# A change to a kernel

A Trainium2 kernel in raw Bass. Each change is traced through the code before it is run; then its result is given, and at the end why.

## The inputs

From the reference program:

~~~python
D_MODEL = 1024
BATCH = 1
SEQ = 1024
DEPTH = 1
DEC_BATCH = 8
DEC_SEQ = 8
PAST_LEN = 512
PAGE_SIZE = 128
DA_HEADS = 4
DA_HD = 64
DA_VD = 2 * DA_HD
DA_WIDTH = DA_HEADS * DA_VD
DA_QK = DA_HEADS * 2 * DA_HD
RW_HEADS = 8
RW_HD = 64
RW_WIDTH = RW_HEADS * RW_HD
RW_W_RANK = 64
RW_A_RANK = 64
RW_G_RANK = 128
RW_PROJ = 3 * RW_WIDTH + RW_W_RANK + RW_A_RANK + RW_G_RANK
RW_GN_EPS = 64e-5
MIX_WIDTH = DA_WIDTH + RW_WIDTH
IN_PROJ = 2 * DA_QK + DA_WIDTH + RW_PROJ
PEER_HEADS = 8
PEER_NKEYS = 128
PEER_EXPERTS = PEER_NKEYS * PEER_NKEYS
PEER_KD = 128
PEER_TOPK = 16
PEER_CHUNK = 128
ROPE_THETA = 10000.0
Q_BLOCK = 128
NORM_EPS = 1e-6
NEG_INF = -1e30
kernel_name = 'hybrid_diffattn_rwkv7_peer_step'
~~~

The reference program's inputs, by name, type and shape:

~~~text
x_prompt: float32 [1, 1024, 1024]
x_sample: float32 [8, 8, 1024]
cache_k: float32 [1, 40, 128, 4, 128]
cache_v: float32 [1, 40, 128, 4, 128]
state_wkv: float32 [1, 8, 8, 64, 64]
state_shift: float32 [1, 8, 1792]
page_table: int32 [8, 4]
attn_norm: float32 [1, 1024]
w_in: float32 [1, 1024, 3328]
w_out: float32 [1, 1024, 1024]
da_lambda_q1: float32 [1, 64]
da_lambda_k1: float32 [1, 64]
da_lambda_q2: float32 [1, 64]
da_lambda_k2: float32 [1, 64]
da_subln: float32 [1, 128]
rw_mu: float32 [1, 1792]
rw_w0: float32 [1, 512]
rw_w_up: float32 [1, 64, 512]
rw_a0: float32 [1, 512]
rw_a_up: float32 [1, 64, 512]
rw_g_up: float32 [1, 128, 512]
rw_k_k: float32 [1, 512]
rw_k_a: float32 [1, 512]
rw_r_k: float32 [1, 8, 64]
rw_ln_w: float32 [1, 512]
rw_ln_b: float32 [1, 512]
ffn_norm: float32 [1, 1024]
peer_wq: float32 [1, 1024, 2048]
peer_sub_keys: float32 [1, 8, 2, 128, 128]
peer_u: float32 [1, 16384, 1024]
peer_v: float32 [1, 16384, 1024]
final_norm: float32 [1024]
~~~

## The kernel

This version passes the check below. Parts that the changes do not touch are left out, as marked.

~~~python
from contextlib import ExitStack
import numpy as np
import concourse.bass as bass
from concourse import mybir
F32 = mybir.dt.float32
U32 = mybir.dt.uint32
I32 = mybir.dt.int32
ALU = mybir.AluOpType
ACT = mybir.ActivationFunctionType
AX_X = mybir.AxisListType.X
P = 128
D = 1024
KD = D // P
SEQ = 1024
PT = SEQ // P
NT = PT + 1
# ... lines 17 to 22 left out
H = 4
HD = 64
VD = 128
QK = H * 2 * HD
RH = 8
# ... lines 28 to 30 left out
IN = 2 * QK + H * VD + RP
# ... lines 32 to 36 left out
PH = 8
NK = 128
# ... lines 39 to 41 left out
    def __init__(self, eng, sem, start=0, carrier=None, first=0):
        self.eng, self.sem, self.n, self.carrier = eng, sem, start + first, carrier
# ... lines 44 to 49 left out
class Mem:
    def __init__(self, nc, ctx, tag):
        self.nc, self.ctx, self.tag, self.sems = nc, ctx, tag, []
    def sb(self, name, shape, dt=F32):
        return self.ctx.enter_context(self.nc.sbuf_tensor(f"{self.tag}_{name}", shape, dt))
    def ps(self, name, shape, dt=F32):
        return self.ctx.enter_context(self.nc.psum_tensor(f"{self.tag}_{name}", shape, dt))
    def sem(self, name, from_zero=False):
        sem = self.nc.alloc_semaphore(f"{self.tag}_{name}")
        if not from_zero:
            self.sems.append(sem)
        return sem
    def prime(self):
        engines = (self.nc.sync, self.nc.gpsimd, self.nc.tensor, self.nc.scalar, self.nc.vector)
        for n, s in enumerate(self.sems):
            engines[n % 5].sem_inc(s, ONE)
        self.nc.all_engine_barrier()
# ... lines 67 to 78 left out
LAST = NT - 1
NBUF = 8
NZ = 4
QW = 2 * NK
# ... lines 83 to 87 left out
LEVELS = 6
SLEVELS = 3
KEYS = PAST + ST
IG = 512
NG = (IN + IG - 1) // IG
NQ, NV = 2 * QK // IG, (2 * QK + H * VD) // IG
CW = 2 * QW
NC = PH * QW // CW
MOST = 4
NU = NG * NT
PASSES = ((0,), (1, 2, 3, 4), (5, 6, 7, 8))
UNITS = tuple((t, n) for tiles in PASSES for n in range(NG) for t in tiles)
def turns_after(g):
    t, n = UNITS[g]
    if g < NG - 1:
        return [(g // 2 + 1, g % 2)]
# ... lines 104 to 134 stand in the diff
        return arg[1] - arg[0]
    if stage == "at":
# ... lines 137 to 145 stand in the diff
    spent, at = [0.0] * len(streams), [0] * len(streams)
    order = []
# ... lines 148 to 154 left out
    for t, items in enumerate(DURING):
        costs = costs_of(items)
# ... lines 157 to 167 left out
    return P if t < LAST else SROWS
# ... lines 169 to 175 stand in the diff
    LO_TANH, LO_READY, KK_SQUARED, LO_COPIED, KK_ROOT, G_COPIED, ZA_TANH, LW_READY, E_READY = range(1, 1 + NA)
# ... lines 177 to 183 left out
    def run(slot, stage):
# ... lines 185 to 195 left out
        for n in range(TOTAL):
# ... lines 197 to 200 left out
            if t < LAST:
                for _ in range(plan[n]):
                    next(front)
                for _ in range(topk_pulls(t, k)):
                    next(choice)
        if next(front, "end") != "end":
# ... lines 207 to 213 stand in the diff
        return UNITS.index((t, NG - 1))
    def rotated_of(units):
        return sum(1 for _, n in UNITS[:units] if n < NQ)
    def copied_of(units):
        return sum(1 for _, n in UNITS[:units] if n >= NQ)
    def cols_of(n):
        return min(IG, IN - n * IG)
    hn_rows = nc.dram_tensor("scratch_hn_rows", (ROWS, D), F32, kind="Internal").ap()
# ... lines 222 to 227 stand in the diff
        st = m.sb("st", [P, 24])
# ... lines 229 to 241 left out
        scores = m.sb("scores", [P, PH, QW])
# ... lines 243 to 284 left out
        hst = m.sb("hst", [P, 4, H])
# ... lines 286 to 299 stand in the diff
        y = m.sb("y", [P, 4, QUART])
        mix = m.sb("mix", [P, D])
        with ExitStack() as early:
# ... lines 303 to 308 stand in the diff
            sstate = e.sb("sstate", [P, NPAIR, SB, RD])
# ... lines 310 to 317 left out
        with ExitStack() as early:
# ... lines 319 to 321 left out
                p = Mem(nc, inner, "tm").sb("p", [P, RP])
# ... lines 323 to 327 left out
            with ExitStack() as inner:
                i_ = Mem(nc, inner, "tm")
                X = i_.sb("X", [P, RH, CH])
                R_ = i_.sb("R", [P, W])
                SA = i_.sb("SA", [P, W])
# ... lines 333 to 340 left out
            qT = e.sb("qT", [P, H, P])
# ... lines 342 to 364 left out
        with ExitStack() as early:
            e = Mem(nc, early, "op")
            op_mT = e.sb("mT", [P, KD, P])
# ... lines 368 to 378 stand in the diff
            g = e.sb("g", [P, W])
# ... lines 380 to 405 left out
        with ExitStack() as early:
            e = Mem(nc, early, "at")
            sprob = e.sb("sprob", [P, KEYS])
# ... lines 409 to 418 stand in the diff
        psO = m.ps("psO", [P, 4, QUART])
        psH = m.ps("psH", [P, 512])
        psW = m.ps("psW", [P, 512])
        B = m.ps("B", [P, 4, 512])
        def sems(tag, names):
            return {n: m.sem(f"{tag}_{n}") for n in names.split()}
# ... lines 425 to 434 left out
        ip = sems("ip", "summed squared scaled turned xT done rotated copied split mu_in shift_in shifted shift_stored zero_in")
        ip_rope_in = [m.sem(f"ip_rope_in{i}") for i in range(MOST)]
# ... lines 437 to 442 stand in the diff
        at = sems("at", """k_in q_in v_in lam_dots lam_exp turned copied scored
            max_ready exp_done A_ready A_turned AT_ready pv_done o_copied o_squared o_sums o_root o_ready
            page_in pidx_ready sconst_in kp_turned kp_copied ATs_done ATs_copied pickw_ready oT_copied""")
        kp_in = [m.sem(f"at_kp_in{i}") for i in range(2)]
        vp_in = [m.sem(f"at_vp_in{i}") for i in range(2)]
# ... lines 448 to 456 stand in the diff
            return [ap[bass.ds(t * P, 32 * n), x * QUART:(x + 1) * QUART].rearrange("(g r) c -> r g c", r=32)
# ... lines 458 to 463 left out
        def _(sp):
            def project_stored(units):
# ... lines 466 to 474 stand in the diff
            def load_rope(t):
                sp.dma_start(ip_rope[:, t % MOST], T["rope"][rows(t), :, :]).then_inc(ip_rope_in[t % MOST], 16)
            def store_unit(g):
# ... lines 478 to 486 left out
                sp.dma_start(T["v_all"][rows(t), :] if n < NV else T["p_all"][rows(t), at_],
                             ip_o[:, g % 2, 0, 0:cn]).then_inc(ip_stored[g % 2], 16)
                if n >= NV:
                    sp.wait_ge(ip["split"], split_of(g + 1))
# ... lines 491 to 496 stand in the diff
# ... lines 497 to 504 left out
                    if 1 <= i <= len(IP):
                        kind, g, q_ = IP[i - 1]
# ... lines 507 to 512 stand in the diff
                            store_unit(g)
# ... lines 514 to 519 stand in the diff
                            if g + 2 < MOST:
                                load_rope(g + 2)
                    if i == IP_FIRST + 2:
                        sp.wait_ge(at["lam_dots"], 1)
                        sp.wait_ge(ip["shift_stored"], 16)
# ... lines 525 to 530 stand in the diff
                if t < LAST:
                    sp.dma_start(p[:], kept_rows[rows(t), :]).then_inc(s["p_in"], 16)
                    sp.dma_start(ps[:], moved_rows[t * P:t * P + P, :]).then_inc(s["p_in"], 16)
                else:
                    sp.dma_start(p[0:R], kept_rows[SEQ:SEQ + R, :]).then_inc(s["p_in"], 16)
                    for b in range(SB):
                        sp.dma_start(ps[b * ST + 1:(b + 1) * ST, :],
                                     moved_rows[1 + SEQ + b * ST:SEQ + (b + 1) * ST, :]).then_inc(s["p_in"], 16)
                    sp.dma_start(ps[0:R:ST, :], moved_shift).then_inc(s["p_in"], 16)
                    for dst, n in ((sstate, "state"), (seq_of, "seq_of"), (seq_row, "seq_row"), (cum, "cum_s"), (tot, "tot_s"),
# ... lines 541 to 555 stand in the diff
# ... lines 556 to 573 left out
            def attend_sample():
# ... lines 575 to 590 left out
                for k in range(5):
# ... lines 592 to 603 stand in the diff
                        if t == LAST:
                            load_w_out(0)
# ... lines 606 to 636 stand in the diff
            def load_hn(t):
                R = rows_of(t)
                sp.wait_ge(op["hn_stored"], 16 * (t + 1))
                if t:
                    sp.wait_ge(f["hnR_done"], 2 * NJ * t)
                sp.dma_start(hn[0:R, :], hn_rows[rows(t, R), :]).then_inc(f["hn_in"], 16)
# ... lines 643 to 657 left out
            def slot(n):
# ... lines 659 to 665 stand in the diff
# ... lines 666 to 677 left out
        def _(pool):
# ... lines 679 to 685 left out
            def constants():
# ... lines 687 to 693 left out
# ... lines 694 to 699 stand in the diff
# ... lines 700 to 707 left out
            def project(part):
                for i in range(*part):
                    if i == 0:
                        pool.wait_ge(set_up, 7)
# ... lines 712 to 718 stand in the diff
# ... lines 719 to 764 left out
        def _(pe):
            pe.wait_ge(first_in, 16 * FIRST_IN)
            def project(part):
                for i in range(*part):
# ... lines 769 to 776 left out
                    if kind == "unit":
                        t, n = UNITS[g]
# ... lines 779 to 795 stand in the diff
# ... lines 796 to 803 left out
            def mix_in_time(t):
                if t == 0:
                    pe.wait_ge(tm_const_in, 16 * TM_CONSTS_IN)
                for t in (t,):
# ... lines 808 to 814 stand in the diff
                                last = nc.tensor.transpose(B[:, 0, n * P:n * P + R], lo[0:R, n * P:(n + 1) * P], ident[0:R, 0:R])
# ... lines 816 to 860 left out
                        if 27 <= k < 47 and lv < NL:
# ... lines 862 to 865 left out
                            if (k - 27) % 4 == 2:
                                pe.wait_ge(s["x_copied"], (LEVELS - 1) * t + lv)
                                for h in range(RH):
                                    for cc in range(G):
# ... lines 870 to 873 left out
# ... lines 874 to 905 stand in the diff
                                    nc.tensor.matmul(B[cp, 1, hc], AK[cp, h, 1, :], v_of(h), start=bool(smp and h % 2),
# ... lines 907 to 913 stand in the diff
# ... lines 914 to 1045 left out
            def project_out(t):
                R = rows_of(t)
                for k in range(OP_STEPS):
# ... lines 1049 to 1055 left out
                    if 6 <= k < 14:
# ... lines 1057 to 1065 stand in the diff
                    if k == 17:
                        pe.wait_ge(op["hn_ready"], t + 1)
                        for n in range(KD):
                            last = nc.tensor.transpose(B[:, n // 4, n % 4 * P:n % 4 * P + R], op_hn[0:R, n * P:(n + 1) * P],
# ... lines 1070 to 1098 stand in the diff
                    if k == TOPK_STEPS - 3:
# ... lines 1100 to 1155 left out
        def _(act):
            act.wait_ge(set_up, 7)
            def project(part):
                for i in range(*part):
                    kind, g, q_ = IP[i - 1] if 1 <= i <= len(IP) else ("end", 0, 0)
                    if kind == "turn" and q_ == 1:
# ... lines 1162 to 1165 left out
                        nc.scalar.activation(ip_r[:, 1, g:g + 1], ip_r[:, 0, g:g + 1], ACT.Sqrt, bias=eps[:, 0:1],
                                             scale=1.0 / D).then_inc(ip["squared"], 1)
                    if kind == "unit" and q_ == 1 and UNITS[g][1] >= NQ:
                        t, n = UNITS[g]
# ... lines 1170 to 1187 stand in the diff
                            nc.scalar.activation(lo[0:R, 64:128], ps[0:R, 3 * W + 64:3 * W + 128], ACT.Copy)
# ... lines 1189 to 1220 left out
                        if k in (20, 21):
                            for n in ((0, 1) if k == 20 else (2, 3)):
                                dst = (qrT, bkT)[n // 2][:, n % 2, :, 0:R]
                                act.wait_ge(s["turned"], 4 * t + n + 1)
                                nc.scalar.activation(dst, B[:, (n + 1) % 4, :].rearrange("p (n t) -> p n t", n=NPAIR)[:, :, 0:R],
                                                     ACT.Copy).then_inc(s["copied"], 1)
                        lv = (k - 27) // 4 + 1
                        if 27 <= k < 47 and lv < NL and (k - 27) % 4 == 1:
# ... lines 1229 to 1235 stand in the diff
                            if kc == 1:
                                act.wait_ge(s["r_done"], u + 1)
# ... lines 1238 to 1316 left out
            def project_out(t):
                R = rows_of(t)
                for k in range(OP_STEPS):
# ... lines 1320 to 1332 left out
                    if k == 18:
                        for half in range(2):
                            act.wait_ge(op["hn_turned"], 2 * t + half + 1)
# ... lines 1336 to 1354 stand in the diff
                for k in range(TOPK_STEPS):
# ... lines 1356 to 1416 left out
        def _(dve):
# ... lines 1418 to 1441 left out
            def scale_rope(t):
# ... lines 1443 to 1446 left out
                nc.vector.tensor_scalar(rope, rope, ip_r[:, 2, t:t + 1], None, ALU.mult).then_inc(ip["scaled"], 1)
# ... lines 1448 to 1454 stand in the diff
                dve.wait_ge(ip["scaled"], UNITS[g][0] + 1)
# ... lines 1456 to 1473 left out
            def project(part):
                for i in range(*part):
                    if 1 <= i <= len(IP):
# ... lines 1477 to 1479 left out
                        if kind == "unit" and q_ == 1 and UNITS[g][1] < NQ:
# ... lines 1481 to 1486 stand in the diff
                            scale_rope(g)
                    if i == IP_FIRST:
                        dve.wait_ge(ip["shift_in"], 16)
                        dve.wait_ge(ip["mu_in"], 16)
# ... lines 1491 to 1496 stand in the diff
                return ap.unsqueeze(2).broadcast_to([R, RH, RD])
            def mix_in_time(t):
                if t == 0:
                    dve.wait_ge(tm_const_in, 16 * TM_CONSTS_IN)
                for t in (t,):
# ... lines 1502 to 1506 left out
                    def level_mask(n):
# ... lines 1508 to 1514 stand in the diff
# ... lines 1515 to 1583 left out
                                nc.vector.tensor_tensor(tt, tt, B[0:R, 0:2, 256:512], ALU.subtract).then_inc(s["t_ready"], 1)
# ... lines 1585 to 1675 left out
            def attend(t):
# ... lines 1677 to 1679 left out
                for t in (t,):
                    n = (t + 1) * P
# ... lines 1682 to 1687 stand in the diff
# ... lines 1688 to 1948 left out
    at = np.arange(P)
# ... lines 1950 to 1982 left out
    for stage in (in_projection, attention, time_mixing, out_projection, peer):
# ... lines 1984 to 1993 left out
    T, arrays = {}, {}
    for name, v in a.items():
        arrays[f"in_{name}"] = v
        T[name] = nc.dram_tensor(f"in_{name}", v.shape, mybir.dt.from_np(v.dtype), kind="ExternalInput").ap()
    for name, shape in OUTS.items():
        T[name] = nc.dram_tensor(f"out_{name}", shape, F32, kind="ExternalOutput").ap()
    for name, shape in SCRATCH.items():
        T[name] = nc.dram_tensor(f"scratch_{name}", shape, F32, kind="Internal").ap()
# ... lines 2002 to 2004 left out
    end = SEQ + SROWS
# ... lines 2006 to 2012 left out
~~~

## The check

Each version is built for the chip and then run in the instruction-level simulator with its race detector on. The run must end, and the outputs must be finite and agree with the reference within bounds. A version can fail by a data race, a semaphore race, a deadlock, NaN or inf, wrong values, a read of memory that it has not written, or a refusal by the build. The simulator fills memory that was never written with NaN and refuses most reads of bytes that still belong to an earlier tile.

## Change 1, to the kernel above

~~~diff
--- before.py
+++ after.py
@@ -104,31 +104,46 @@
     early = {(1, 0): [(4, 0)], (2, 0): [(4, 1)], (1, NG - 1): [(5, 0)], (2, NG - 1): [(5, 1), (6, 0)],
              (3, NG - 1): [(6, 1)], (5, 0): [(7, 0), (7, 1)], (6, 0): [(8, 0), (8, 1)]}
     return early.get((t, n), [])
+def fold_order():
+    order = [("T", 0, 0), ("T", 0, 1)]
+    for c in range(1, 2 * PH):
+        order += [("T", c, 0), ("T", c, 1), ("R", c - 1, 0), ("R", c - 1, 1)]
+    return tuple(order + [("R", 2 * PH - 1, 0), ("R", 2 * PH - 1, 1)])
+FOLD = fold_order()
 def projection_steps():
     steps = [("turn", 0, 0), ("turn", 0, 1)]
     for g in range(NU):
         steps += [("unit", g, 0), ("unit", g, 1)] + [("turn", t, half) for t, half in turns_after(g)]
+        if g == NG - 1:
+            steps += [("fold", u, 0) for u in range(len(FOLD))]
     return tuple(steps)
 IP = projection_steps()
 IP_STEPS = len(IP) + 3
-IP_FIRST = IP.index(("unit", NG, 0))
-IP_HALF = (IP_FIRST + IP_STEPS) // 2 - 6
+IP_FIRST = IP.index(("fold", 0, 0))
+IP_COST = {"unit": 3.4, "turn": 1.0, "fold": 1.0, "end": 0.5}
+def ip_cost(i):
+    return IP_COST[IP[i][0] if i < len(IP) else "end"]
+IP_HALF = next(i for i in range(IP_FIRST, IP_STEPS)
+               if sum(ip_cost(j) for j in range(IP_FIRST, i)) >= 0.5 * sum(ip_cost(j) for j in range(IP_FIRST, IP_STEPS)))
 FILL = (((("ip", (0, IP_FIRST)),),),
         ((("ip", (IP_FIRST, IP_HALF)),), (("gap", 4), ("tm", 0), ("at", 0), ("op", 0))),
         ((("ip", (IP_HALF, IP_STEPS)),), (("tm", 1), ("at", 1), ("op", 1)), (("topk", 0),)))
 DURING = tuple((("tm", t + 2), ("at", t + 2), ("op", t + 2)) for t in range(LAST - 1))
-COST = {"gap": 3.0, "ip": 3.3, "tm": 1.9, "at": 1.3, "op": 2.0, "topk": 1.8}
+COST = {"gap": 3.0, "tm": 1.9, "at": 1.3, "op": 2.2, "topk": 1.8}
 COST_LAST_AT = 3.3
 LAST_OP_BY = 64
 TM_LABELS = tuple(k for k in range(66) if k not in (1, 4, 5, 13))
+TM_LABELS_LAST = tuple(sorted(TM_LABELS + (48.25, 48.5, 48.75, 52.25, 52.5, 52.75)))
 AT_STEPS = 45
 SB_STEPS = 6
 SB_LEAD = 10
 SB_LONG = 12
-OP_STEPS = 40
+OP_STEPS = 32
 TOPK_STEPS = 8 * PH // 2 + 6
 TOPK_FROM, TOPK_FROM_LAST, TOPK_TO = 2, 66, 120
 ACT_LAG, SUM_LAG = 2, 3
+def tm_labels(t):
+    return TM_LABELS if t < LAST else TM_LABELS_LAST
 def steps_of(item):
     stage, arg = item
     if stage == "ip":
@@ -137,9 +152,15 @@
         return AT_STEPS if arg < LAST else SB_LEAD + 5 + SB_STEPS * (SB - 1) + SB_LONG
     if stage == "gap":
         return arg
-    return {"tm": len(TM_LABELS), "op": OP_STEPS, "topk": TOPK_STEPS}[stage]
+    return {"tm": len(tm_labels(arg)) if stage == "tm" else 0, "op": OP_STEPS, "topk": TOPK_STEPS}[stage]
 def costs_of(items):
-    return [COST_LAST_AT if item == ("at", LAST) else COST[item[0]] for item in items for _ in range(steps_of(item))]
+    costs = []
+    for item in items:
+        if item[0] == "ip":
+            costs += [ip_cost(i) for i in range(*item[1])]
+        else:
+            costs += [COST_LAST_AT if item == ("at", LAST) else COST[item[0]]] * steps_of(item)
+    return costs
 def merged(streams):
     costs = [costs_of(items) for items in streams]
     left = [sum(c) for c in costs]
@@ -169,7 +190,8 @@
 def peer(nc, T):
     slots = [(t, j, h) for t in range(NT) for j in range(NJ if t < LAST else NJ // 2) for h in range(PH)]
     TOTAL = len(slots)
-    loads = [n for _ in PASSES for n in range(NG)]
+    loads = [("w_in", n) for n in range(NG)] + [("peer_wq", n) for n in range(NC)]
+    loads += [("w_in", n) for _ in PASSES[1:] for n in range(NG)]
     plan = pulls()
     FIRST_IN, CONSTS_IN, TM_CONSTS_IN = 2, 7, 15
     NA, ND = 9, 4
@@ -207,7 +229,17 @@
             raise ValueError("steps are left over")
     def load_of(g):
         t, n = UNITS[g]
-        return NG * next(i for i, tiles in enumerate(PASSES) if t in tiles) + n
+        i = next(i for i, tiles in enumerate(PASSES) if t in tiles)
+        return NG * i + n + (NC if i else 0)
+    def bank_of(g):
+        return (g if g < NG else g + len(FOLD)) % 3
+    def fold_load(c_):
+        return NG + c_ // 4
+    def fold_bank(u):
+        return (NG + u) % 3
+    def fold_evicted(u):
+        half = FOLD[u][2]
+        return half, sum(1 for v_ in FOLD[:u + 1] if v_[2] == half)
     def last_of(load):
         return max(g for g in range(NU) if load_of(g) == load)
     def last_unit(t):
@@ -222,6 +254,7 @@
     kept_rows = nc.dram_tensor("scratch_kept_rows", (ROWS, RP), F32, kind="Internal").ap()
     moved_rows = nc.dram_tensor("scratch_moved_rows", (1 + ROWS, RP), F32, kind="Internal").ap()
     moved_shift = nc.dram_tensor("scratch_moved_shift", (SB, RP), F32, kind="Internal").ap()
+    wk_rows = nc.dram_tensor("scratch_wk_rows", (NC, P, 4, KD * NK), F32, kind="Internal").ap()
     with ExitStack() as ctx:
         m = Mem(nc, ctx, "pe")
         ident = m.sb("ident", [P, P])
@@ -286,14 +319,15 @@
         with ExitStack() as early:
             e = Mem(nc, early, "ip")
             ip_w = e.sb("w", [P, 2, KD, IG])
-            ip_x = e.sb("x", [P, D])
-            ip_g = e.sb("g", [P, KD])
-            ip_rope = e.sb("rope", [P, MOST, 4, 32])
-            ip_r = e.sb("r", [P, 3, NT])
+            ip_xT = e.sb("xT", [P, MOST, KD, P])
+            ip_o = e.sb("o", [P, 2, 3, IG])
             ip_turn = e.sb("turn", [P, 2, 512])
             mu = e.sb("mu", [P, RP])
-            ip_xT = e.sb("xT", [P, MOST, KD, P])
-            ip_o = e.sb("o", [P, 2, 3, IG])
+            e.sb("hold_hnR", [P, 2 * P])
+            ip_x = e.sb("x", [P, D])
+            ip_rope = e.sb("rope", [P, MOST, 4, 32])
+            ip_g = e.sb("g", [P, KD])
+            ip_r = e.sb("r", [P, 3, NT])
         buf = [m.sb(f"buf{b}", [P, 2 * D]) for b in range(NBUF)]
         hnR = m.sb("hnR", [P, 2, D])
         hn = m.sb("hn", [P, D])
@@ -303,6 +337,12 @@
             e = Mem(nc, early, "at")
             kT = e.sb("kT", [P, H, SEQ])
             vs = e.sb("v", [P, PT, H * VD])
+        with ExitStack() as early:
+            e = Mem(nc, early, "wk")
+            keys = e.sb("keys", [P, PH, 2, NK])
+            wqT = e.sb("wqT", [P, 2, D])
+            e.sb("hold_v", [P, H * VD])
+            wkc = e.sb("wkc", [P, 2, KD, NK])
         with ExitStack() as early:
             e = Mem(nc, early, "tm")
             big = e.sb("big", [P, NPAIR, SB, CH])
@@ -368,11 +408,6 @@
             op_h = e.sb("h", [P, D])
             op_gf = e.sb("gf", [P, D])
             op_hn = e.sb("hn", [P, D])
-        with ExitStack() as early:
-            e = Mem(nc, early, "op")
-            op_qT = e.sb("qT", [P, 2, 4, P])
-            e.sb("hold_h", [P, D])
-            op_keys = e.sb("keys", [P, 2, 4, NK])
         m.sb("small_part", [P, 4 * D])
         with ExitStack() as early:
             e = Mem(nc, early, "tm")
@@ -409,10 +444,10 @@
             vnew = e.sb("vnew", [ST, 2, H * VD])
             at_sq.append(e.sb("sq_s", [P, H * VD]))
         with ExitStack() as early:
-            w_out = Mem(nc, early, "op").sb("w", [P, 2, KD, 512])
+            w_out = Mem(nc, early, "op").sb("w", [P, KD, D])
         with ExitStack() as early:
             e = Mem(nc, early, "op")
-            wqr = e.sb("wq", [P, 2, KD, CW])
+            wkr = e.sb("wkr", [P, 2, 4, KD, NK])
         m.sb("large_part", [P, 8 * D])
         with ExitStack() as early:
             ipB = Mem(nc, early, "ip").ps("B", [P, 3, 512])
@@ -437,6 +472,9 @@
         ip_w_in = [m.sem(f"ip_w_in{i}") for i in range(2)]
         ip_x_in = [m.sem(f"ip_x_in{i}") for i in range(2)]
         ip_stored = [m.sem(f"ip_stored{i}") for i in range(2)]
+        wk = sems("wk", "keys_in done")
+        wk_stored = [m.sem(f"wk_stored{i}") for i in range(2)]
+        wk_out = [m.sem(f"wk_out{i}") for i in range(2)]
         s = sems("tm", """act_part dve_part p_in sstate_in lo_turned lora_done cum_done turned copied
             paired masked ml_ready x_done x_copied y_done t_ready sp_ready r_done r_copied sa_done sa_copied yy_done
             st_done state_ready big_ready y_centered y_squared y_sum y_root out_ready state_stored""")
@@ -448,9 +486,8 @@
         vnew_in = [m.sem(f"at_vnew_in{i}") for i in range(2)]
         w_out_in = [m.sem(f"op_w_out_in{i}") for i in range(2)]
         op = sems("op", """h_in gf_in turned copied summed added h_stored squared root hn_ready
-            hn_stored hn_turned hnT q_done q_copied scores_done sc_copied""")
-        wq_in = [m.sem(f"op_wq_in{i}") for i in range(2)]
-        keys_in = [m.sem(f"op_keys_in{i}") for i in range(2)]
+            hn_stored hn_turned hnT scores_done sc_copied""")
+        wk_in = [m.sem(f"op_wk_in{i}") for i in range(2)]
         block = ctx.enter_context(nc.Block())
         def quarters(ap, t):
             n = 4 if t < LAST else 2
@@ -466,9 +503,10 @@
                 for i in range(2):
                     sp.wait_ge(ip_stored[i], stored_of(units, i))
             def load_w(i):
-                cn = cols_of(loads[i])
-                at_ = loads[i] * IG
-                sp.dma_start(ip_w[:, i % 2, :, 0:cn], T["w_in"].rearrange("(k p) n -> p k n", p=P)[:, :, at_:at_ + cn]
+                name, n = loads[i]
+                cn = cols_of(n) if name == "w_in" else IG
+                at_ = n * IG
+                sp.dma_start(ip_w[:, i % 2, :, 0:cn], T[name].rearrange("(k p) n -> p k n", p=P)[:, :, at_:at_ + cn]
                              ).then_inc(ip_w_in[i % 2], 16)
             def load_x(t):
                 sp.dma_start(ip_xs[t % 2], T["x"][rows(t), :]).then_inc(ip_x_in[t % 2], 16)
@@ -491,6 +529,13 @@
                     sp.dma_start(moved_rows[1 + t * P:1 + (t + 1) * P, at_], ip_o[:, g % 2, 1, 0:cn]
                                  ).then_inc(ip_stored[g % 2], 16)
                     sp.dma_start(kept_rows[rows(t), at_], ip_o[:, g % 2, 2, 0:cn]).then_inc(ip_stored[g % 2], 16)
+            def store_fold(u):
+                c_ = FOLD[u][1]
+                for v_ in (u - 1, u):
+                    i, n = fold_evicted(v_)
+                    sp.wait_ge(wk_out[i], n)
+                sp.dma_start(wk_rows[c_ // 4, :, c_ % 4, :],
+                             wkc[:, c_ % 2].rearrange("p k n -> p (k n)")).then_inc(wk_stored[c_ % 2], 16)
             def project(part):
                 for i in range(*part):
                     if i == 0:
@@ -507,6 +552,9 @@
                         if kind == "unit" and q_ == 1 and last_of(load_of(g)) == g and load_of(g) + 2 < len(loads):
                             sp.wait_ge(ip["done"], g + 1)
                             load_w(load_of(g) + 2)
+                        if kind == "fold" and FOLD[g][0] == "T" and FOLD[g][1] % 4 == 3 and FOLD[g][2] == 1:
+                            sp.wait_ge(wk["done"], g + 1)
+                            load_w(fold_load(FOLD[g][1]) + 2)
                     if 2 <= i < len(IP) + 2:
                         kind, g, q_ = IP[i - 2]
                         if kind == "unit" and q_ == 1:
@@ -514,6 +562,8 @@
                             t, n = UNITS[g]
                             if n == 1 and t + MOST < NT:
                                 load_rope(t + MOST)
+                        if kind == "fold" and FOLD[g][0] == "R" and FOLD[g][2] == 1:
+                            store_fold(g)
                         if kind == "turn" and q_ == 1 and g + 2 < NT:
                             sp.wait_ge(ip["summed"], g + 1)
                             load_x(g + 2)
@@ -525,6 +575,9 @@
                         sp.wait_ge(ip["zero_in"], 16)
                         load_p(0)
                     yield
+            def fold_stored():
+                for i in range(2):
+                    sp.wait_ge(wk_stored[i], 16 * PH)
             def load_p(t):
                 project_stored(last_unit(t) + 1)
                 R = rows_of(t)
@@ -541,15 +594,17 @@
                                    (tri, "tri_s")):
                         sp.dma_start(dst[:], T[n]).then_inc(s["sstate_in"], 16)
             def load_w_out(half):
-                sp.dma_start(w_out[:, half], T["w_out"].rearrange("(k p) n -> p k n", p=P)[
-                    :, :, half * 512:(half + 1) * 512]).then_inc(w_out_in[half], 16)
+                sp.dma_start(w_out[:, 4 * half:4 * half + 4], T["w_out"].rearrange("(k p) n -> p k n", p=P)[
+                    :, 4 * half:4 * half + 4]).then_inc(w_out_in[half], 16)
             def mix_in_time(t):
-                for k in TM_LABELS:
+                for k in tm_labels(t):
                     if k == 2:
                         if t:
                             sp.wait_ge(op["scores_done"], NC * t)
                         sp.dma_start(at_k[:], T["k_all"][rows(t), :]).then_inc(at["k_in"], 16)
                         sp.dma_start(mix[:, 0:QK], T["q"][rows(t), :]).then_inc(at["q_in"], 16)
+                        if t == 1:
+                            fold_stored()
                         if t < LAST:
                             sp.dma_start(vs[:, t, :], T["v_all"][rows(t), :]).then_inc(at["v_in"], 16)
                     if k == 64 and t == LAST:
@@ -592,12 +647,11 @@
                     yield
             def project_out(t):
                 R = rows_of(t)
-                def load_wq(c_):
-                    sp.dma_start(wqr[:, c_ % 2], T["peer_wq"].rearrange("(k p) n -> p k n", p=P)[:, :, c_ * CW:(c_ + 1) * CW]
-                                 ).then_inc(wq_in[c_ % 2], 16)
-                def load_keys(c_):
-                    sp.dma_start(op_keys[:, c_ % 2].rearrange("p (h c) n -> p h c n", h=2), T["sub_keys"][:, 2 * c_:2 * c_ + 2]
-                                 ).then_inc(keys_in[c_ % 2], 16)
+                def load_wk(c_):
+                    if t == 0 and c_ == 0:
+                        fold_stored()
+                    sp.dma_start(wkr[:, c_ % 2].rearrange("p c k n -> p c (k n)"), wk_rows[c_]
+                                 ).then_inc(wk_in[c_ % 2], 16)
                 for k in range(OP_STEPS):
                     if k == 0:
                         sp.wait_ge(at["o_ready"], t + 1)
@@ -606,31 +660,28 @@
                             load_w_out(1)
                         sp.dma_start(op_h[0:R], T["x"][rows(t, R), :]).then_inc(op["h_in"], 16)
                         sp.dma_start(op_gf[:], T["ffn_norm"].partition_broadcast(P)).then_inc(op["gf_in"], 16)
-                    if k in (10, 14):
-                        sp.wait_ge(op["summed"], 2 * t + (k - 6) // 4)
-                        load_wq((k - 10) // 4)
+                    if k == 14:
+                        sp.wait_ge(op["summed"], 2 * t + 2)
+                        load_wk(0)
+                        load_wk(1)
                     if k == 15:
                         sp.wait_ge(op["added"], t + 1)
                         sp.dma_start(T["h"][rows(t, R), :], op_h[0:R]).then_inc(op["h_stored"], 16)
                     if k == 17:
                         sp.wait_ge(op["hn_ready"], t + 1)
                         sp.dma_start(hn_rows[rows(t, R), :], op_hn[0:R]).then_inc(op["hn_stored"], 16)
-                        load_keys(0)
-                        load_keys(1)
-                    if k in (23, 27):
-                        sp.wait_ge(op["q_done"], NC * t + (k - 19) // 4)
-                        load_wq((k - 23) // 4 + 2)
-                    if k in (26, 30):
-                        sp.wait_ge(op["scores_done"], NC * t + (k - 22) // 4)
-                        load_keys((k - 26) // 4 + 2)
-                    if k == OP_STEPS - 1 and t < LAST:
-                        load_after(t)
-                    yield
-            def load_after(t):
-                sp.wait_ge(op["scores_done"], NC * (t + 1))
-                sp.wait_ge(op["h_stored"], 16 * (t + 1))
-                sp.wait_ge(op["hn_stored"], 16 * (t + 1))
-                load_p(t + 1)
+                    if k in (21, 24):
+                        sp.wait_ge(op["scores_done"], NC * t + (k - 18) // 3)
+                        load_wk((k - 21) // 3 + 2)
+                    if k == 25 and t == 1:
+                        sp.wait_ge(ip["summed"], NT)
+                        load_hn(0)
+                    if k == 25 and t < LAST:
+                        sp.wait_ge(op["hn_turned"], 2 * t + 2)
+                        sp.wait_ge(op["h_stored"], 16 * (t + 1))
+                        sp.wait_ge(op["hn_stored"], 16 * (t + 1))
+                        load_p(t + 1)
+                    yield
             def topk(t):
                 for _ in range(TOPK_STEPS):
                     yield
@@ -659,7 +710,6 @@
                 t, k = n // PER, n % PER
                 if n == 0:
                     project_stored(NU)
-                    load_hn(0)
                     load_y(0)
                 if t and k == 4:
                     load_gy(t)
@@ -694,6 +744,7 @@
                 pool.dma_start(p[0:SB, :], T["shift"]).then_inc(ip["shift_in"], 16)
                 none = T["x"][ROWS - 2:ROWS, :].rearrange("a b -> (a b)").unsqueeze(0)
                 pool.dma_start(moved_rows[0:1, :], none[:, 0:RP]).then_inc(ip["zero_in"], 16)
+                pool.dma_start(keys[:], T["sub_keys"]).then_inc(wk["keys_in"], 16)
                 pool.dma_start(wa_0[0:1, :], T["rw_w0"].unsqueeze(0)).then_inc(tm_const_in, 16)
                 pool.dma_start(wa_0[64:65, :], T["rw_a0"].unsqueeze(0)).then_inc(tm_const_in, 16)
                 for n in vec:
@@ -712,7 +763,7 @@
                         constants()
                     yield
             def mix_in_time(t):
-                for _ in TM_LABELS:
+                for _ in tm_labels(t):
                     yield
             def project_out(t):
                 for _ in range(OP_STEPS):
@@ -779,17 +830,45 @@
                         load = load_of(g)
                         if q_ == 0:
                             pe.wait_ge(ip["xT"], 2 * t + 2)
-                            if g >= 3 and UNITS[g - 3][1] < NQ:
+                            if NG <= g < NG + 3:
+                                half, n_ = fold_evicted(len(FOLD) + g - NG - 3)
+                                pe.wait_ge(wk_out[half], n_)
+                            elif g >= 3 and UNITS[g - 3][1] < NQ:
                                 pe.wait_ge(ip["rotated"], rotated_of(g - 2))
                             elif g >= 3:
                                 pe.wait_ge(ip["copied"], copied_of(g - 2))
                             pe.wait_ge(ip_w_in[load % 2], 16 * (load // 2 + 1))
                         for k in range(4 * q_, 4 * q_ + 4):
-                            last = nc.tensor.matmul(ipB[:, g % 3, 0:cols_of(n)], ip_xT[:, t % MOST, k, :],
+                            last = nc.tensor.matmul(ipB[:, bank_of(g), 0:cols_of(n)], ip_xT[:, t % MOST, k, :],
                                                     ip_w[:, load % 2, k, 0:cols_of(n)], start=(k == 0), stop=(k == KD - 1))
                         if q_ == 1:
                             last.then_inc(ip["done"], 1)
-                    yield
+                    if kind == "fold":
+                        fold_keys(g)
+                    yield
+            def fold_keys(u):
+                what, c_, half = FOLD[u]
+                h, cc, load = c_ // 2, c_ % 2, fold_load(c_)
+                if u < 3:
+                    pe.wait_ge(ip["copied"], copied_of(NG + u - 2))
+                else:
+                    i, n = fold_evicted(u - 3)
+                    pe.wait_ge(wk_out[i], n)
+                if what == "T":
+                    pe.wait_ge(ip_w_in[load % 2], 16 * (load // 2 + 1))
+                    for k in range(4):
+                        last = nc.tensor.transpose(ipB[:, fold_bank(u), k * P:(k + 1) * P],
+                                                   ip_w[:, load % 2, 4 * half + k, c_ % 4 * NK:(c_ % 4 + 1) * NK], ident[:])
+                else:
+                    pe.wait_ge(wk["keys_in"], 16)
+                    for v_ in (FOLD.index(("T", c_, 0)), FOLD.index(("T", c_, 1))):
+                        i, n = fold_evicted(v_)
+                        pe.wait_ge(wk_out[i], n)
+                    for k in range(4):
+                        d = 4 * half + k
+                        last = nc.tensor.matmul(ipB[:, fold_bank(u), k * NK:(k + 1) * NK], wqT[:, c_ % 2, d * P:(d + 1) * P],
+                                                keys[:, h, cc, :], start=True, stop=True)
+                last.then_inc(wk["done"], 1)
             def from_state(n, pr, cp, bank, smp):
                 if not smp:
                     nc.tensor.matmul(B[cp, bank, pr * P:(pr + 1) * P], qrT[:, n, pr, cp],
@@ -808,7 +887,7 @@
                     R, smp = rows_of(t), int(t == LAST)
                     G = 1 if smp else 2
                     NL = SLEVELS if smp else LEVELS
-                    for k in TM_LABELS:
+                    for k in tm_labels(t):
                         if k == 8:
                             pe.wait_ge(s["act_part"], NA * t + LO_READY)
                             for n in range(2):
@@ -874,32 +953,35 @@
                                         last = nc.tensor.matmul(B[cp, bank, 256 + col:256 + col + CH], X[cp, h, :], Tt[cp, h, :],
                                                                 start=True, stop=True)
                                 last.then_inc(s["y_done"], 1)
-                        cc, kc = (k - 48) // 6, (k - 48) % 6
+                        cc, kc = int(k - 48) // 6, (k - 48) % 6
                         if 48 <= k < 48 + 6 * G:
                             u = 2 * t + cc
                             cp = slice(cc * CH, (cc + 1) * CH)
                             def v_of(h):
                                 return ps[cp, 2 * W + h * RD:2 * W + (h + 1) * RD]
-                            if kc == 0:
-                                pe.wait_ge(s["t_ready"], LEVELS * t + NL)
-                                pe.wait_ge(s["sp_ready"], u + 1)
-                                for h in range(RH):
+                            if kc == 0 or smp and kc < 1:
+                                if kc == 0:
+                                    pe.wait_ge(s["t_ready"], LEVELS * t + NL)
+                                    pe.wait_ge(s["sp_ready"], u + 1)
+                                for h in (range(int(8 * kc), int(8 * kc) + 2) if smp else range(RH)):
                                     if h % 2 == 0:
                                         from_state(0, h // 2, cp, 2, smp)
                                     last = nc.tensor.matmul(B[cp, 2, h * CH:(h + 1) * CH], AK[cp, h, 0, :], v_of(h),
                                                             start=bool(smp and h % 2), stop=True, skip_group_check=True)
-                                last.then_inc(s["r_done"], 1)
+                                if h == RH - 1:
+                                    last.then_inc(s["r_done"], 1)
                             if kc == 2:
                                 pe.wait_ge(s["r_copied"], u + 1 + smp)
                                 for h in range(RH):
                                     last = nc.tensor.matmul(B[cp, 3, h * CH:(h + 1) * CH], Tt[cp, h, :],
                                                             R_[cp, h * CH:(h + 1) * CH], start=True, stop=True)
                                 last.then_inc(s["sa_done"], 1)
-                            if kc == 4:
-                                pe.wait_ge(s["sa_copied"], u + 1)
-                                if smp:
-                                    pe.wait_ge(s["sp_ready"], u + 2)
-                                for h in range(RH):
+                            if kc == 4 or smp and 4 < kc < 5:
+                                if kc == 4:
+                                    pe.wait_ge(s["sa_copied"], u + 1)
+                                    if smp:
+                                        pe.wait_ge(s["sp_ready"], u + 2)
+                                for h in (range(int(8 * (kc - 4)), int(8 * (kc - 4)) + 2) if smp else range(RH)):
                                     if h % 2 == 0:
                                         from_state(1, h // 2, cp, 1, smp)
                                     hc = slice(h * CH, (h + 1) * CH)
@@ -907,7 +989,8 @@
                                                      stop=False, skip_group_check=True)
                                     last = nc.tensor.matmul(B[cp, 1, hc], AB[cp, h, 1, :], SA[cp, hc], start=False, stop=True,
                                                             skip_group_check=True)
-                                last.then_inc(s["yy_done"], 1)
+                                if h == RH - 1:
+                                    last.then_inc(s["yy_done"], 1)
                                 if not smp:
                                     for h in range(RH):
                                         hp = slice(64 * (h % 2), 64 * (h % 2) + 64)
@@ -1057,9 +1140,10 @@
                         half, n0 = (k - 6) // 4, (k - 6) % 4 * 2
                         if n0 == 0:
                             pe.wait_ge(op["copied"], 2 * t + 2)
-                            pe.wait_ge(w_out_in[half], 16 * (t + 1))
+                        if half == 0 and n0 in (0, 4):
+                            pe.wait_ge(w_out_in[n0 // 4], 16 * (t + 1))
                         for n in (n0, n0 + 1):
-                            last = nc.tensor.matmul(B[0:R, 2 + half, :], op_mT[:, n, 0:R], w_out[:, half, n, :], start=(n == 0),
+                            last = nc.tensor.matmul(B[0:R, 2 + half, :], op_mT[:, n, 0:R], w_out[:, n, half * 512:(half + 1) * 512], start=(n == 0),
                                                     stop=(n == KD - 1))
                         if n0 == 6:
                             last.then_inc(op["summed"], 1)
@@ -1070,29 +1154,16 @@
                                                        ident[0:R, 0:R])
                             if n % 4 == 3:
                                 last.then_inc(op["hn_turned"], 1)
-                    if 19 <= k < 19 + 4 * NC:
-                        n_, j = (k - 19) // 4, (k - 19) % 4
-                        if j == 0:
+                    if 19 <= k < 19 + 3 * NC and (k - 19) % 3 < 2:
+                        n_, q_ = (k - 19) // 3, (k - 19) % 3
+                        if q_ == 0:
                             pe.wait_ge(op["hnT"], 2 * t + 2)
-                            pe.wait_ge(wq_in[n_ % 2], 16 * (2 * t + n_ // 2 + 1))
-                            if n_ >= 2:
-                                pe.wait_ge(op["q_copied"], NC * t + n_ - 1)
-                        for n in range(KD):
-                            last = nc.tensor.matmul(B[:, n_ % 2, j * P:j * P + R], wqr[:, n_ % 2, n, j * P:(j + 1) * P],
-                                                    mix[:].rearrange("p (k t) -> p k t", k=KD)[:, n, 0:R],
-                                                    start=(n == 0), stop=(n == KD - 1))
-                        if j == 3:
-                            last.then_inc(op["q_done"], 1)
-                    if k in (24, 28, 32, 36):
-                        n_ = (k - 24) // 4
-                        pe.wait_ge(op["q_copied"], NC * t + n_ + 1)
-                        pe.wait_ge(keys_in[n_ % 2], 16 * (2 * t + n_ // 2 + 1))
-                        if n_ >= 2:
-                            pe.wait_ge(op["sc_copied"], NC * t + n_ - 1)
-                        for j in range(4):
-                            last = nc.tensor.matmul(B[0:R, 2 + n_ % 2, j * NK:(j + 1) * NK], op_qT[:, n_ % 2, j, 0:R],
-                                                    op_keys[:, n_ % 2, j, :], start=True, stop=True)
-                        last.then_inc(op["scores_done"], 1)
+                            pe.wait_ge(wk_in[n_ % 2], 16 * (2 * t + n_ // 2 + 1))
+                        for n in range(4 * q_, 4 * q_ + 4):
+                            last = nc.tensor.matmul(B[0:R, n_, :], mix[:].rearrange("p (k t) -> p k t", k=KD)[:, n, 0:R],
+                                                    wkr[:, n_ % 2, :, n, :], start=(n == 0), stop=(n == KD - 1))
+                        if q_ == 1:
+                            last.then_inc(op["scores_done"], 1)
                     yield
             def topk(t):
                 for k in range(TOPK_STEPS):
@@ -1170,18 +1241,29 @@
                         act.wait_ge(ip["done"], g + 1)
                         act.wait_ge(ip_stored[g % 2], stored_of(g, g % 2))
                         act.wait_ge(ip["scaled"], t + 1)
-                        nc.scalar.activation(ip_o[:, g % 2, 0, 0:cols_of(n)], ipB[:, g % 3, 0:cols_of(n)], ACT.Copy,
+                        nc.scalar.activation(ip_o[:, g % 2, 0, 0:cols_of(n)], ipB[:, bank_of(g), 0:cols_of(n)], ACT.Copy,
                                              scale=ip_r[:, 2, t:t + 1]).then_inc(ip["copied"], 1)
+                    if kind == "fold" and FOLD[g][2] == 0:
+                        fold_keys(g)
                     if i == IP_FIRST:
                         act.wait_ge(at["lam_dots"], 1)
                         nc.scalar.activation(lam[:, 0:2], lam[:, 2:4], ACT.Exp).then_inc(at["lam_exp"], 1)
                     yield
+            def fold_keys(u):
+                what, c_, _ = FOLD[u]
+                act.wait_ge(wk["done"], u + 1)
+                if what == "T":
+                    nc.scalar.activation(wqT[:, c_ % 2, 0:512], ipB[:, fold_bank(u), :], ACT.Copy).then_inc(wk_out[0], 1)
+                else:
+                    act.wait_ge(wk_stored[c_ % 2], 16 * (c_ // 2))
+                    nc.scalar.activation(wkc[:, c_ % 2, 0:4, :], ipB[:, fold_bank(u), :].rearrange("p (k n) -> p k n", k=4),
+                                         ACT.Copy).then_inc(wk_out[0], 1)
             def mix_in_time(t):
                 for t in (t,):
                     R, smp = rows_of(t), int(t == LAST)
                     G = 1 if smp else 2
                     NL = SLEVELS if smp else LEVELS
-                    for k in TM_LABELS:
+                    for k in tm_labels(t):
                         if k == 6:
                             act.wait_ge(s["dve_part"], ND * t + MIXED)
                             nc.scalar.activation(lo[0:R, 0:64], ps[0:R, 3 * W:3 * W + 64], ACT.Tanh)
@@ -1229,7 +1311,7 @@
                             act.wait_ge(s["x_done"], LEVELS * t + lv + 1)
                             nc.scalar.activation(X[0:R].rearrange("p (f h) k -> p f (h k)", f=2), B[0:R, 0:2, 0:256],
                                                  ACT.Copy).then_inc(s["x_copied"], 1)
-                        cc, kc = (k - 48) // 6, (k - 48) % 6
+                        cc, kc = int(k - 48) // 6, (k - 48) % 6
                         if 48 <= k < 48 + 6 * G:
                             u = 2 * t + cc
                             cp = slice(cc * CH, (cc + 1) * CH)
@@ -1336,19 +1418,12 @@
                             nc.scalar.activation(mix[:].rearrange("p (k t) -> p k t", k=KD)[:, 4 * half:4 * half + 4, 0:R],
                                                  B[:, half, :].rearrange("p (k t) -> p k t", k=4)[:, :, 0:R],
                                                  ACT.Copy).then_inc(op["hnT"], 1)
-                    if k in (23, 27, 31, 35):
-                        n_ = (k - 23) // 4
-                        act.wait_ge(op["q_done"], NC * t + n_ + 1)
-                        if n_ >= 2:
-                            act.wait_ge(op["scores_done"], NC * t + n_ - 1)
-                        nc.scalar.activation(op_qT[:, n_ % 2, :, 0:R], B[:, n_ % 2, :].rearrange("p (j t) -> p j t", j=4)[:, :, 0:R],
-                                             ACT.Copy).then_inc(op["q_copied"], 1)
-                    if k in (25, 29, 33, 37):
-                        n_ = (k - 25) // 4
+                    if k >= 21 and k % 3 == 0 and (k - 21) // 3 < NC:
+                        n_ = (k - 21) // 3
                         act.wait_ge(op["scores_done"], NC * t + n_ + 1)
                         if t:
                             act.wait_ge(c["sc_read"], PH * (t - 1) + 2 * n_ + 2)
-                        nc.scalar.activation(scores[0:R, 2 * n_:2 * n_ + 2, :].rearrange("p h n -> p (h n)"), B[0:R, 2 + n_ % 2, :],
+                        nc.scalar.activation(scores[0:R, 2 * n_:2 * n_ + 2, :].rearrange("p h n -> p (h n)"), B[0:R, n_, :],
                                              ACT.Copy).then_inc(op["sc_copied"], 1)
                     yield
             def topk(t):
@@ -1448,7 +1523,7 @@
             def rotate(g):
                 rope = ip_rope[:, UNITS[g][0] % MOST]
                 cos = rope[:, 0:2, :].unsqueeze(1).broadcast_to([P, 2 * H, 2, 32])
-                src = ipB[:, g % 3, :].rearrange("p (h s d) -> p h s d", h=2 * H, s=2)
+                src = ipB[:, bank_of(g), :].rearrange("p (h s d) -> p h s d", h=2 * H, s=2)
                 pr = ip_turn[:, 0, :].rearrange("p (h s d) -> p h s d", h=2 * H, s=2)
                 sw = ip_turn[:, 1, :].rearrange("p (h s d) -> p h s d", h=2 * H, s=2)
                 dve.wait_ge(ip["done"], g + 1)
@@ -1481,6 +1556,8 @@
                             rotate(g)
                         if kind == "unit" and q_ == 1 and UNITS[g][1] >= NV:
                             split(g)
+                        if kind == "fold" and FOLD[g][2] == 1:
+                            fold_keys(g)
                     if 2 <= i < len(IP) + 2:
                         kind, g, q_ = IP[i - 2]
                         if kind == "turn" and q_ == 1:
@@ -1491,6 +1568,15 @@
                         nc.vector.tensor_tensor(p[0:SB, :], p[0:SB, :], mu[0:SB, :], ALU.mult).then_inc(ip["shifted"], 1)
                         constants()
                     yield
+            def fold_keys(u):
+                what, c_, _ = FOLD[u]
+                dve.wait_ge(wk["done"], u + 1)
+                if what == "T":
+                    nc.vector.tensor_copy(wqT[:, c_ % 2, 512:1024], ipB[:, fold_bank(u), :]).then_inc(wk_out[1], 1)
+                else:
+                    dve.wait_ge(wk_stored[c_ % 2], 16 * (c_ // 2))
+                    nc.vector.tensor_copy(wkc[:, c_ % 2, 4:8, :], ipB[:, fold_bank(u), :].rearrange("p (k n) -> p k n", k=4)
+                                          ).then_inc(wk_out[1], 1)
             def heads(ap, n=RH):
                 return ap.rearrange("p (h d) -> p h d", h=n)
             def over(ap, R):
@@ -1508,7 +1594,7 @@
                         nc.vector.tensor_tensor(ML[0:R, n % 2], AB[0:R, :, 0, :],
                                                 lev[0:R, n, :].unsqueeze(1).broadcast_to([R, RH, CH]),
                                                 ALU.mult).then_inc(s["ml_ready"], 1)
-                    for k in TM_LABELS:
+                    for k in tm_labels(t):
                         if k == 3:
                             if t in (0, LAST):
                                 if smp:
@@ -1682,6 +1768,8 @@
                     for k in range(AT_STEPS):
                         if k == 5:
                             dve.wait_ge(at["turned"], 2 * t + 1)
+                            if t == 0:
+                                dve.wait_ge(wk["done"], len(FOLD))
                             nc.vector.tensor_copy(kT[:, :, t * P:(t + 1) * P], B[:, 0, :].rearrange("p (h t) -> p h t", h=H)
                                                   ).then_inc(at["copied"], 1)
                         if k == 6:
~~~

### Trace

1. Hunks in order.
 - `fold_order`, `FOLD`, `IP`, `ip_cost`, `IP_HALF`: new "fold" steps and step costs. `TM_LABELS_LAST` adds six fractional labels. `OP_STEPS` becomes 32.
 - `loads`, `load_of`, `bank_of`, `fold_*`: indices for `ip_w` and `ipB`. New DRAM scratch `wk_rows`.
 - SBUF: the `ip` block is reordered; `keys`, `wqT`, `wkc` overlay `kT`/`vs`; `op_qT` and `op_keys` go; `w_out` becomes `[P, KD, D]`; `wkr` replaces `wqr`.
 - Semaphores: `wk`, `wk_stored`, `wk_out`, `wk_in` come in; `q_done`, `q_copied`, `wq_in`, `keys_in` of `op` go.
 - SP: `load_w`, `store_fold`, `fold_stored`, `load_wk`, earlier `load_p`, and `load_hn(0)` moved from slot 0 to `op` step 25 of tile 1.
 - Pool loads `keys`. PE gets `fold_keys`, split sample matmuls and new scores. ACT and DVE evict the folds.

2. Sizes. IN = 1024 + 512 + 1792 = 3328, so NG = 7, NU = 63, NQ = 2, NV = 3, NC = 4. `FOLD` has 32 T and 32 R entries, 64 in all. Its start is T0,T0,T1,T1,R0,R0,T2,T2,R1,R1,T3,T3.

3. Weight loads. Loads 0..6 are `w_in`, 7..10 `peer_wq`, 11..24 `w_in` again; `load_of` gives 7i + n + 4 for later passes, so 11 at g = 7 and 24 at g = 62. Units 5 and 6 request loads 7 and 8. T with c = 3, 7, 11, 15 requests 9, 10, 11, 12 after `sp.wait_ge(wk["done"], g + 1)`. Unit passes continue with 13. Each buffer parity is released by its own last reader, and `16 * (load // 2 + 1)` counts correctly.

4. Do banks change owner too early? Unit 4 uses bank 1, unit 5 bank 2, unit 6 bank 0. Fold 0 uses (7+0)%3 = 1 and waits `copied_of(5)`, which includes unit 4; folds 1 and 2 follow likewise. Fold u then waits the eviction of u-3. Unit 7 has bank 71%3 = 2, last held by fold 61; `fold_evicted(64 + 7 - 7 - 3)` is fold 61. Units 8 and 9 wait folds 62 and 63. Unit 10 has bank 2 and waits unit 7. The rotation holds.

5. Fold data. T transposes a 128 x 128 weight block into [kd, d]; ACT writes columns 0..511 of `wqT`, DVE 512..1023. R multiplies `wqT[:, c_ % 2, d*P...]` by `keys[:, h, cc, :]`, giving [d, n]. Both `wk_out` counts for T are waited before R. Is `wqT[c%2]` overwritten while R(c-2) reads it? R(c-2) stands before T(c) in `FOLD`, and the eviction waits `wk["done"] >= u+1`; matmuls complete in program order, as the Trainium skill's TensorE page says, so the read is over. Several `start=True` in one bank accumulate nothing and use disjoint columns.

6. `wkc` reuse: c = 2 waits `wk_stored[0] >= 16`, the store of c = 0; c = 15 waits 112, after c = 1..13 odd. `store_fold` waits both halves. Each parity stores 8 times, and `fold_stored` asks 16*8 = 128: full counts, as the DMA page requires. Could SP hang at T(3,1), index 11? PE there needs fold 8, R(1,0), whose ACT copy waits 0. Later ones need stores four c back, already issued.

7. Overlay on attention memory. `keys` 8 KiB and `wqT` 8 KiB lie under `kT` (16 KiB); `hold_v` is 2 KiB, the size of `vs[:, 0]`; `wkc` lies on tiles 1..4. The first `kT` copy waits `wk["done"] >= 64`, so PE has read `keys` and `wqT`. The `vs` load at t = 1 follows `fold_stored()`; tile 0 touches only the hold. The fold costs 64 of roughly 227 units in that part and attention 0 begins near the middle, so the wait looks backward.

8. New scores. `load_wk(0)` and `(1)` at step 14 follow `summed >= 2t+2`, so both `w_out` halves are read. `w_out` and `wkr` are both 32 KiB, the size of `large_part`. Loads 2 and 3 wait scores 1 and 2; PE waits `16*(2t + n_//2 + 1)`: for t = 0, 16,16,32,32. Banks 0 and 1 are free by `hnT >= 2t+2`; banks 2 and 3 by the chain to `hn_ready`. ACT at steps 21, 24, 27, 30 copies after `scores_done`. The next `tm` writes B at label 8 after `act_part`, a later ACT increment. In the last step of K, both `w_out` halves have been waited at n0 = 0 and 4.

9. Are the score operands legal? The moving side is `wkr[:, b, :, n, :]`, 4 x 128 = 512 columns, output 512 fp32, one bank. The stationary side is [P, R]. That fits the TensorE limits.

10. Earlier `load_p(t+1)` at step 25. It waits `hn_turned`, `h_stored` and `hn_stored`, which cover `op_hn` and `op_h`; `op_mT` is read before `summed`, `op_gf` before `hn_ready`. The former score wait protected `op_qT`/`op_keys`, now gone.

11. Fractional labels. For the sample tile, 48.25 gives `int(0.25)//6` = 0 and heads 2,3; 48.75 heads 6,7 with the increment at h = 7. 52.5 gives heads 4,5. Non-sample tiles never see fractions. The DVE lines for these labels are left out; integer comparisons of kc would skip them.

12. `ip` overlay: w 32 + xT 16 + o 12 + turn 4 = 64 KiB, exactly `buf`. mu 7 KiB + hold 1 KiB = `hnR`. `ip_x` 4 KiB = `hn`. rope, g, r fall on `y`. `load_y(0)` still follows `project_stored(NU)`. `load_hn(0)` follows `ip["summed"] >= 9`, the same event that lets `load_x` overwrite an x buffer. Does that SP wait block? Tile 8's turn follows unit (6,0), early in the third part, while op(1) step 25 is near 0.94 of its stream, so what it needs has been issued.

13. A remaining doubt: `hn_in` used to imply every `ip` store was finished; now it does not. `hnR` lies on `mu`, and `psH` shares bank 2 with `ipB` (unit 61). If slot 0 on PE relied only on `hn_in`, it could meet the late copy of unit 61. The slot lines of PE, ACT and Pool are left out, so the printed lines show neither the failure nor its closure.

14. Weighing: folds, loads, banks, stores and scores all close. The riskiest new access is the early `hn` load on `ip_x`, closed for those bytes by `sp.wait_ge(ip["summed"], NT)`; the lost transitive order of step 13 is the possible data race. The forecast is a pass, with a race as the chief alternative.

Verdict before the run: it passes the check (chance of passing: 63 in 100).

### Result

The version deadlocked.

~~~text
DeadlockException: Deadlock detected!
simulate(): machine quiescent with 40 timeline(s) still parked — deadlock:
  Core 0: SP waits for an instruction of its own.
  Core 0: SP is stuck at I-330 (EventSemaphore, just before kernel.py:585): pe_ip_st
~~~

## Trying a fix

The message puts SP just before line 585, the first `p` load of `load_p`; the cut name `pe_ip_st` fits `ip_stored`, waited on in `project_stored`. The new cost total from `IP_FIRST` is 64 + 380.8 + 10 + 1.5 = 456.3, half 228.15. Unit 31, the last of tile 1, ends at 64 + 170 + 2 = 236, so `IP_HALF` stops after unit 30. `load_p(1)` in `op` 0 therefore precedes SP's own store of unit 31. The 0.5 in `IP_HALF` set this off. That store's step starts at 237.0, while `op` step 25 starts at 243.3 of 258.7, or 0.94, so the split needs about 252; delaying `load_p` alone cannot suffice. As trace step 13 feared, early `hn_in` no longer implies that every `ip` store was finished; waits on Pool, PE, ACT and DVE state that order directly.

~~~diff
--- before.py
+++ after.py
@@ -125,5 +125,5 @@
     return IP_COST[IP[i][0] if i < len(IP) else "end"]
 IP_HALF = next(i for i in range(IP_FIRST, IP_STEPS)
-               if sum(ip_cost(j) for j in range(IP_FIRST, i)) >= 0.5 * sum(ip_cost(j) for j in range(IP_FIRST, IP_STEPS)))
+               if sum(ip_cost(j) for j in range(IP_FIRST, i)) >= 0.6 * sum(ip_cost(j) for j in range(IP_FIRST, IP_STEPS)))
 FILL = (((("ip", (0, IP_FIRST)),),),
         ((("ip", (IP_FIRST, IP_HALF)),), (("gap", 4), ("tm", 0), ("at", 0), ("op", 0))),
@@ -241,4 +241,8 @@
         half = FOLD[u][2]
         return half, sum(1 for v_ in FOLD[:u + 1] if v_[2] == half)
+    def leave_projection(eng, i):
+        if i == IP_STEPS - 1:
+            for b in range(2):
+                eng.wait_ge(ip_stored[b], stored_of(NU, b))
     def last_of(load):
         return max(g for g in range(NU) if load_of(g) == load)
@@ -759,4 +763,5 @@
             def project(part):
                 for i in range(*part):
+                    leave_projection(pool, i)
                     if i == 0:
                         pool.wait_ge(set_up, 7)
@@ -818,4 +823,5 @@
             def project(part):
                 for i in range(*part):
+                    leave_projection(pe, i)
                     kind, g, q_ = IP[i] if i < len(IP) else ("end", 0, 0)
                     if kind == "turn":
@@ -1229,4 +1235,5 @@
             def project(part):
                 for i in range(*part):
+                    leave_projection(act, i)
                     kind, g, q_ = IP[i - 1] if 1 <= i <= len(IP) else ("end", 0, 0)
                     if kind == "turn" and q_ == 1:
@@ -1563,4 +1570,5 @@
                         if kind == "turn" and q_ == 1:
                             scale_rope(g)
+                    leave_projection(dve, i)
                     if i == IP_FIRST:
                         dve.wait_ge(ip["shift_in"], 16)
~~~

At 0.6 the second part holds about 274 of cost, so unit 31's store falls near 0.88 of it, before `op` step 25 at 0.94; this assumes the left-out merge is proportional. The closing waits stand at `IP_STEPS - 1`, after SP's last store step, so they look backward and ask only for the final count. Remaining risks are a hidden fault in the overlays or in the left-out lines for fractional labels. A pass is the likelier outcome. Chance of passing: 72 in 100.

The patched version passed the check.

The run confirms that the larger first share ends the deadlock; the patched version was not run on a chip. The threshold 273.78 is passed at 276.0, so "about 274" is low and unit 31's store step ends at 0.87. No printed line ties the split to that store, so the order still rests on the cost figures and on the left-out merge. `leave_projection` rests on a guess at left-out slot lines, was not tested alone, and may order more than is needed. It gives up overlap between the projection's last stores and the other engines' later work.

## Why change 1 failed

The deciding rule comes from the code and the message: SP issues in program order, so a wait in its stream can count only on stores of its own that stand earlier. `UNITS` makes unit 31 tile 1's last, and `last_unit(1) + 1` asks for 32 units.

Before the change, `(IP_FIRST + IP_STEPS) // 2 - 6` kept that store in the second `FILL` entry. A chip would hang too: no other engine posts those increments, and the Trainium skill's page on debugging hangs lists unsatisfiable waits (not run).

The trace in hindsight. Step 10 was incomplete: it checked what the earlier `load_p(t+1)` overwrites and left out its first line, `project_stored(last_unit(t) + 1)`. Step 7 used "roughly 227 units" for the part without asking where it ends; the sum is 229.2 and the next unit is 31. Step 12 tested blocking for the `ip["summed"]` wait in op(1), whose turns the third entry holds; the store wait in op(0) was left untested. Step 14 was therefore false where it said that the stores close, and it named a data race as the chief risk. Step 2 counted units but did not locate `last_unit(1)`. `UNITS`, `FILL`, `IP_COST` and `early` print enough to find it.

The original kernel also called `load_p(1)` inside op(0), by `load_after`. With 125 steps after `IP_FIRST`, its `IP_HALF` falls at offset 56, while unit 31's store is at offset 53. Only two steps of the part come after that store, and nothing in the printed code states that margin.

The doubt in step 13 about the early `load_hn(0)` stays open. The failing run stopped at a deadlock, and the patched version adds waits there, so neither run shows whether a race existed without them.

To carry over. When a change moves the split between instruction streams that are merged in order, recompute which item falls on each side, and check for each wait on one engine that the increments it needs from that same engine are issued earlier.
